# A change to a kernel

A Trainium2 kernel in raw Bass. Each change is traced through the code before it is run; then its result is given, and at the end why.

## The inputs

From the reference program:

~~~python
D_MODEL = 1024
BATCH = 1
SEQ = 256
DEPTH = 2
N_A_LAYERS = DEPTH // 2
N_B_LAYERS = DEPTH - N_A_LAYERS
N_DENSE_LAYERS = (DEPTH + 1) // 2
N_MOE_LAYERS = DEPTH // 2
MLA_HEADS = 8
MLA_NOPE = 64
MLA_ROPE = 32
MLA_V = 64
MLA_QK = MLA_NOPE + MLA_ROPE
MLA_Q_LORA = 384
MLA_KV_LORA = 256
ROPE_BASE = 10000.0
SB_HEADS = 16
SB_KV_HEADS = 4
SB_GROUP = SB_HEADS // SB_KV_HEADS
SB_HEAD_DIM = 64
D_FF = 2816
N_EXPERTS = 8
TOP_K = 2
D_FF_EXPERT = 2816
PLE_DIM = 256
Q_BLOCK = 128
EPS = 1e-6
kernel_name = "yoco_mla_stickbreaking_moe_ple"
~~~

The reference program's inputs, by name, type and shape:

~~~text
x: float32 [1, 256, 1024]
p: float32 [2, 1, 256, 256]
positions: int32 [1, 256]
norm_attn_a: float32 [1, 1024]
w_a_in: float32 [1, 1024, 672]
norm_q_lat: float32 [1, 384]
norm_kv_lat: float32 [1, 256]
w_q_up: float32 [1, 384, 768]
w_kv_up: float32 [1, 256, 1024]
qk_norm_q: float32 [1, 96]
qk_norm_k: float32 [1, 96]
w_a_out: float32 [1, 512, 1024]
norm_kv_shared: float32 [1024]
w_kv_shared: float32 [1024, 512]
norm_attn_b: float32 [1, 1024]
w_q_b: float32 [1, 1024, 1024]
w_o_b: float32 [1, 1024, 1024]
norm_ffn: float32 [2, 1024]
w_ffn_gu: float32 [1, 1024, 5632]
w_ffn_down: float32 [1, 2816, 1024]
w_router: float32 [1, 1024, 8]
w_exp_gu: float32 [1, 8, 1024, 5632]
w_exp_down: float32 [1, 8, 2816, 1024]
norm_ple: float32 [2, 1024]
w_ple_gate: float32 [2, 1024, 1024]
w_ple_up: float32 [2, 256, 1024]
~~~

## The kernel

This version passes the check below. Parts that the changes do not touch are left out, as marked.

~~~python
from contextlib import ExitStack
import math
import numpy as np
import concourse.bass as bass
from concourse import mybir
F32 = mybir.dt.float32
F32R = mybir.dt.float32r
I32 = mybir.dt.int32
ALU = mybir.AluOpType
ACT = mybir.ActivationFunctionType
AX = mybir.AxisListType
P = 128
D = 1024
T = 256
NT = T // P
KD = D // P
# ... lines 17 to 19 left out
QK = NOPE + ROPE
# ... lines 21 to 23 left out
HB, G, HD = 16, 4, 64
FF = 2816
GW = 256
NG = FF // GW
NF = FF // P
E = 8
SLOTS = 96
TILES = (3, 3, 3, 2, 3, 3, 3, 2)
TURN_RANK = (0, 1, 2, 6, 3, 4, 5, 7)
PINNED = 1024.0
GROUPS = ((0, 8), (8, 8), (16, 6))
EUNITS = 35
# ... lines 36 to 39 left out
G_ATTN_A, G_FFN, G_PLE, G_KVS, G_ATTN_B, G_LAT = 0, 8, 24, 40, 48, 56
NGAIN = G_LAT + NLAT
def ring_plan():
# ... lines 43 to 56 left out
    tail = [("ple_up1", 0)] + [("ple_gate1", u) for u in range(4)]
    return order, tail, front
def expert_plan():
    def gu(g):
        return [("gu", g, k) for k in range(KD)]
    def down(g):
        return [("down", g, u) for u in range(GROUPS[g][1] // 2)]
    lead = gu(0) + gu(1)
    rest = down(0) + gu(2) + down(1)
    body = rest + gu(0) + down(2) + gu(1)
    alone = rest + down(2)
    place = {("lead", "gu", 0, k): (2048 * (k + 1)) % (8 * 2048) for k in range(KD)}
    place.update({("lead", "gu", 1, k): 1024 * 17 + 2048 * k for k in range(KD)})
    for kind in ("body", "alone"):
        place.update({(kind, "down", 0, u): 1024 * 16 + 2048 * u for u in range(4)})
        place.update({(kind, "gu", 2, k): 1024 * 24 + 1536 * k if k < 6 else 1536 * (k - 6) for k in range(KD)})
        place.update({(kind, "down", 1, u): 1024 * 3 + 2048 * u for u in range(4)})
        place.update({(kind, "down", 2, u): 1024 * 27 + 2048 * u for u in range(3)})
# ... lines 75 to 79 left out
    free["alone"] = [9, 10, 11, 12, *gu2_first, 2, 3, 4, 5, 24, 25, 26]
    free["body"] = [1, 2, 3, 4, 5, 5, 6, 7, 8, 8, 9, 10, *range(11, 15), *range(15, 23), 24, 25, 26, *range(28, 36)]
    free["end"] = [*free["body"][:16], 24, 25, 26]
    return lead, body, alone, place, free
def build(nc, a, out):
    order, tail, FRONT = ring_plan()
    LEAD, BODY, ALONE, home, place_free = expert_plan()
    DENSE_UNITS = 3 * NG
    place = {k: i for i, k in enumerate(order)}
    unit_no = {k: (i + 1) % 8 if i < 8 else i for i, k in enumerate(LEAD + ALONE)}
    es = ExitStack()
    def sb(name, shape, dt=F32, stack=None):
        return (stack or es).enter_context(nc.sbuf_tensor(name, shape, dt))
    def sem(name):
        return es.enter_context(nc.semaphore(name))
    ps = es.enter_context(nc.psum_tensor("ps", [P, 8, 512], F32))
    h = sb("h", [P, NT, D])
    hs = sb("hs", [P, NT, D])
    hnT = sb("hnT", [P, KD, T])
    junk = sb("junk", [P, D])
    ident = sb("ident", [P, P])
    lower = sb("lower", [P, P])
    before = sb("before", [P, P])
    ones = sb("ones", [P, P])
    slot_no = sb("slot_no", [P, 3, 2 * P])
    earlier = sb("earlier", [P, E, E])
    turn_rank = sb("turn_rank", [P, E])
    turn_cap = sb("turn_cap", [P, E])
    gains_raw = sb("gains_raw", [NGAIN, P])
    gainT = sb("gainT", [P, NGAIN])
    pT = sb("pT", [P, 2, 2, T])
    wr = sb("wr", [P, KD, E])
    ffn_gain = sb("ffn_gain", [P, D])
    sumsq = sb("sumsq", [P, 6, NT])
    rstd = sb("rstd", [P, 6, NT])
    mean_sq = sb("mean_sq", [P, 9 * NT, HA])
    newton = sb("newton", [P, HA])
    before_experts = ExitStack()
    ring = sb("ring", [P, NSLOT, SLOT], F32, before_experts)
    ph = ExitStack()
# ... lines 120 to 124 left out
    pos_i = sb("pos_i", [P, NT], I32, ph)
# ... lines 126 to 134 left out
    latT = sb("latT", [P, NLAT, T], F32, ph)
# ... lines 136 to 143 left out
    qkT = sb("qkT", [QK, 2, HA, T], F32, ph)
# ... lines 145 to 149 left out
    numbers = ExitStack()
    slot_no_i = sb("slot_no_i", [P, 3, 2 * P], I32, numbers)
# ... lines 152 to 162 left out
    d_silu = sb("d_silu", [P, 2, T], F32, dense_parts)
    d_h = sb("d_h", [P, 2, T], F32, dense_parts)
    d_high = sb("d_high", [P, 2, T], F32R, dense_parts)
    d_low = sb("d_low", [P, 2, T], F32R, dense_parts)
    dense_parts.close()
    ph.close()
    ph = ExitStack()
    hnT2 = sb("hnT2", [P, KD, T], F32, ph)
    negT = sb("negT", [P, P], F32, ph)
    qTB = sb("qTB", [P, KD, T], F32, ph)
    kTB = sb("kTB", [P, G, T], F32, ph)
    vB = sb("vB", [P, NT, G * HD], F32, ph)
    gates = ExitStack()
    sig0 = sb("sig0", [P, NT, D], F32, gates)
    gates.close()
    zm = sb("zm", [P, 3, 1536], F32, ph)
    sp = sb("sp", [P, 3, 1536], F32, ph)
    oTB = sb("oTB", [P, KD, T], F32, ph)
    ph.close()
    before_experts.close()
    moe = ExitStack()
    wring = sb("wring", [P, 33 * 1024], F32, moe)
    route = ExitStack()
    lg = sb("lg", [P, NT, E], F32, route)
    cmp_gt = sb("cmp_gt", [P, NT, E, E], F32, route)
    cmp_eq = sb("cmp_eq", [P, NT, E, E], F32, route)
    rank = sb("rank", [P, NT, E], F32, route)
    top = sb("top", [P, NT], F32, route)
    ntop = sb("ntop", [P, NT], F32, route)
    picked = sb("picked", [P, NT, E], F32, route)
    gexp = sb("gexp", [P, NT, E], F32, route)
    gsum = sb("gsum", [P, NT], F32, route)
    gate = sb("gate", [P, NT, E], F32, route)
    slot_of = sb("slot_of", [P, NT, E], F32, route)
    load = sb("load", [P, E], F32, route)
    load_rank = sb("load_rank", [P, E], F32, route)
    hot = sb("hot", [P, E, E], F32, route)
    hot_of = sb("hot_of", [P, NT, E, E], F32, route)
    turn_load = sb("turn_load", [P, E], F32, route)
    turn_no = sb("turn_no", [P, E], F32, route)
    turn_gate = sb("turn_gate", [P, NT, E], F32, route)
    turn_slot = sb("turn_slot", [P, NT, E], F32, route)
    over_slot = sb("over_slot", [P, NT, E], F32, route)
    expert_at = sb("expert_at", [P, E], I32, route)
    excess = sb("excess", [P, E + 1], I32, route)
    pick = sb("pick", [P, NT, 2 * P], F32, route)
    pickT = sb("pickT", [P, 2, T], F32R, route)
    xg = sb("xg", [P, KD, SLOTS], F32, route)
    e_silu = sb("e_silu", [P, 6, P], F32, route)
    e_h = sb("e_h", [P, 6, P], F32, route)
    ehT = sb("ehT", [P, 6, P], F32, route)
    ye_high = sb("ye_high", [P, 2, 512], F32R, route)
    ye_low = sb("ye_low", [P, 2, 512], F32R, route)
# ... lines 216 to 223 stand in the diff
    pool_chain, dve_chain, act_chain = map(sem, ("pool_chain", "dve_chain", "act_chain"))
    ident_ready, consts_ready, masks_b_ready = map(sem, ("ident_ready", "consts_ready", "masks_b_ready"))
    gains_T, gains_read, p_T, pT_done = map(sem, ("gains_T", "gains_read", "p_T", "pT_done"))
    sq_done, mean_ready, seed_ready, hs_done, hT_done, hnT_done, h_updated = map(
        sem, ("sq_done", "mean_ready", "seed_ready", "hs_done", "hT_done", "hnT_done", "h_updated"))
    angles_done, trig_done = map(sem, ("angles_done", "trig_done"))
    a_ready, lat_sq_done, lat_scaled, lat_T, latT_done = map(
        sem, ("a_ready", "lat_sq_done", "lat_scaled", "lat_T", "latT_done"))
    q_done, kv_done, kpe_copied, tab_done, q_squared, k_squared, squares_read, qk_ready = map(
        sem, ("q_done", "kv_done", "kpe_copied", "tab_done", "q_squared", "k_squared", "squares_read", "qk_ready"))
    qk_T, qT_done, kT_done, kT_high_done = map(sem, ("qk_T", "qT_done", "kT_done", "kT_high_done"))
    sc_ready, sc_read, exp_done, probs_ready, probs_T, probsT_done, oA_ready, oTA_done, a_out_ready, o_b_ready = map(
        sem, ("sc_ready", "sc_read", "exp_done", "probs_ready", "probs_T", "probsT_done", "oA_ready", "oTA_done", "a_out_ready", "o_b_ready"))
    high_done, low_done = map(sem, ("high_done", "low_done"))
    hn_ready, hn_high_done, hn_low_done = map(sem, ("hn_ready", "hn_high_done", "hn_low_done"))
    d_gu_half, d_gu_first, d_gu, d_silu_done, d_act_done, d_high_done, d_low_done, d_down, d_sum_ready = map(
        sem, ("d_gu_half", "d_gu_first", "d_gu", "d_silu_done", "d_act_done", "d_high_done", "d_low_done", "d_down", "d_sum_ready"))
    gate_ready, up_ready, sig_done = map(sem, ("gate_ready", "up_ready", "sig_done"))
    k_ready, v_ready, qB_ready, kTB_done, vB_done, qTB_done = map(sem, ("k_ready", "v_ready", "qB_ready", "kTB_done", "vB_done", "qTB_done"))
    z_ready, zm_done, ln_done, sp_done, sum_ready, w_done, att_done, oB_ready, oTB_done = map(
        sem, ("z_ready", "zm_done", "ln_done", "sp_done", "sum_ready", "w_done", "att_done", "oB_ready", "oTB_done"))
    lg_ready, top_found, top_done, gexp_done, picked_done, pos_ready, route_done, order_done = map(
        sem, ("lg_ready", "top_found", "top_done", "gexp_done", "picked_done", "pos_ready", "route_done", "order_done"))
    e_pick, e_pickT, e_pickT_done, e_xg, e_xg_done, e_used, e_silu_done, e_act_done = map(
# ... lines 248 to 253 stand in the diff
    def view(pos, k, n):
        return slot_of_unit(pos)[:, 0:k * n].rearrange("p (k n) -> p k n", k=k)
    def rows(w, k0, k1):
        return w.rearrange("(k p) n -> p k n", p=P)[:, k0:k1, :]
    def gu_rows(w, u):
        g, k0 = u // 2, (u % 2) * 4
        return w.rearrange("(k p) (s n) -> p k s n", p=P, s=2)[:, k0:k0 + 4, :, g * GW:(g + 1) * GW]
# ... lines 261 to 267 left out
    def arrivals(units, slot, first=0):
        return sum(16 * (2 if name in TWO_LOADS else 1) for i, (name, _) in enumerate(units) if (first + i) % NSLOT == slot)
    def landed_wait(eng, pos):
        slot = pos % NSLOT
        eng.wait_ge(landed[slot], arrivals(order[:pos + 1], slot))
    def expert_landed(eng, i, n):
        front = arrivals(order, i) if i < NSLOT else 0
        eng.wait_ge(landed[i], front + 16 * (n + 1) if isinstance(n, int) else n * 16 + (front + 16))
    def unit_at(kind, name, g, i):
        start = home[kind, name, g, i]
        n = 1024 if name == "down" else P * GROUPS[g][1]
        return wring[:, start:start + 2 * n].rearrange("p (s n) -> p s n", s=2)
    def expert_dma(sp_, kind, name, g, i, e):
        f0 = GROUPS[g][0]
        if name == "gu":
            w = a["w_exp_gu"][0, bass.ds(e, 1)].rearrange("e k n -> (e k) n").rearrange("(k p) (s n) -> p k s n", p=P, s=2)
            src = w[:, i, :, f0 * P:(f0 + GROUPS[g][1]) * P]
        else:
            w = a["w_exp_down"][0, bass.ds(e, 1)].rearrange("e k n -> (e k) n")
            src = rows(w, f0 + 2 * i, f0 + 2 * i + 2)
        sp_.dma_start(unit_at(kind, name, g, i), src).then_inc(landed[unit_no[name, g, i]], 16)
    def used_count(kind, name, g):
        last_ = {"lead": LEAD, "body": BODY, "alone": ALONE}[kind]
        at = max(j for j, u in enumerate(last_) if u[:2] == (name, g)) + 1
# ... lines 292 to 297 stand in the diff
            "kv_up": (a["w_kv_up"][0], 2, HA * (NOPE + VD), 2), "a_out": (a["w_a_out"][0], 2, D, 4),
            "ffn_down": (a["w_ffn_down"][0], 2, D, NF), "ple_gate0": (a["w_ple_gate"][0], 2, D, KD),
            "ple_up0": (a["w_ple_up"][0], 2, D, 2), "kv_shared": (a["w_kv_shared"], 4, 2 * G * HD, KD),
            "q_b": (a["w_q_b"][0], 2, D, KD), "o_b": (a["w_o_b"][0], 2, D, KD),
        }
        if name == "ffn_gu":
            dst, src = view(pos, 4, 2 * GW), gu_rows(a["w_ffn_gu"][0], u)
            for s in range(2):
                sp_.dma_start(dst[:, :, s * GW:(s + 1) * GW], src[:, :, s, :]).then_inc(landed[pos % NSLOT], 16)
# ... lines 307 to 309 left out
        dst, src = view(pos, k1 - k0, n), rows(w, k0, k1)
        sp_.dma_start(dst, src).then_inc(landed[pos % NSLOT], 16)
    def released(name, u):
        return {
            "a_in": (a_ready, NT), "q_up": (q_done, NT), "kv_up": (kv_done, NT), "a_out": (a_out_ready, NT),
            "ffn_gu": (d_gu if u % 2 else d_gu_half, u // 2 + 1), "ffn_down": (d_down, u + 1), "ple_gate0": (gate_ready, NT),
# ... lines 316 to 328 left out
    def r_norm(k, t):
        return NT * k + t + (3 * NT if k else 0)
    @block.sync
    def _(sp_):
        for t in range(NT):
            sp_.dma_start(h[:, t, :], a["x"][0, t * P:(t + 1) * P, :]).then_inc(x_in[t], 16)
        for i, (w, n, r0) in enumerate((
            ("norm_attn_a", 8, G_ATTN_A), ("norm_ffn", 16, G_FFN), ("norm_ple", 16, G_PLE), ("norm_attn_b", 8, G_ATTN_B),
# ... lines 337 to 343 left out
        for w, gain in enumerate((a["qk_norm_q"], a["qk_norm_k"])):
# ... lines 345 to 348 left out
        sp_.dma_start(ffn_gain[:, :], a["norm_ffn"][1:2, :].to_broadcast([P, D])).then_inc(ffn_gain_in, 16)
# ... lines 350 to 354 left out
        def loads(kind, units, n, e_of, free):
            for i, (name, g, u) in enumerate(units):
                c = place_free[free][i]
                if isinstance(n, int):
                    if EUNITS * n + c:
                        sp_.wait_ge(e_used, EUNITS * n + c)
                else:
                    sp_.wait_ge(e_used, n * EUNITS + c)
                expert_dma(sp_, kind, name, g, u, e_of(i))
        for k, (name, g, u) in enumerate(LEAD):
# ... lines 365 to 367 left out
                sp_.wait_ge(o_b_ready, NT)
            expert_dma(sp_, "lead", name, g, u, 0)
        e = 0
        for n in range(E - 1):
            if n == 0:
                sp_.wait_ge(order_done, 1)
            after = sp_.value_load(expert_at[0:1, n + 1:n + 2], min_val=0, max_val=E - 1)
# ... lines 375 to 384 stand in the diff
                    for base in (1, 2):
                        n = sp_.snap(passes)
                        e = sp_.value_load(expert_at[0:1, bass.ds(i, 1)], min_val=0, max_val=E - 1)
# ... lines 388 to 398 stand in the diff
                sp_.wait_ge(h_updated, 8 + 2 * t + half + 1)
                sp_.dma_start(out[0, t * P:(t + 1) * P, cols], h[:, t, cols]).then_inc(out_sem, 16)
        sp_.wait_ge(out_sem, 16 * 2 * NT)
    @block.gpsimd
    def _(pool):
        chain = [0]
        def link(ins):
            chain[0] += 1
            ins.then_inc(pool_chain, 1)
            pool.wait_ge(pool_chain, chain[0])
        link(pool.memset(ident[:], 0.0))
        pool.affine_select(out=ident[:], in_=ident[:], compare_op=ALU.not_equal, fill=1.0, base=0,
                           pattern=[[-1, P]], channel_multiplier=1).then_inc(ident_ready, 1)
        link(pool.memset(ones[:], 1.0))
        link(pool.affine_select(out=lower[:], in_=ones[:], compare_op=ALU.is_ge, fill=0.0, base=0,
                                pattern=[[-1, P]], channel_multiplier=1))
# ... lines 415 to 428 left out
        for i in range(E):
            link(pool.memset(turn_rank[:, i:i + 1], float(TURN_RANK[i])))
            if i == 0 or TILES[i] < 3:
                link(pool.memset(turn_cap[:, i:i + 1], 32.0 * TILES[i] + (0.0 if i else PINNED)))
# ... lines 433 to 440 left out
    def _(act):
        chain = [0]
        def link(ins):
            chain[0] += 1
            ins.then_inc(act_chain, 1)
            act.wait_ge(act_chain, chain[0])
        def load_ln_exp():
            act.preload_act_table_set("natural_log_exp_and_others")
        def rsqrt_seed(r, dst):
            act.wait_ge(mean_ready, r + 1)
            link(act.activation(dst, mean_sq[:, r, 0:dst.shape[1]], ACT.Ln))
            act.activation(dst, dst, ACT.Exp, scale=-0.5).then_inc(seed_ready, 1)
        def norm_tile(k, t):
# ... lines 454 to 457 left out
            if NT * k + t:
                act.wait_ge(sq_done, NT * k + t)
            act.activation(junk[:], h[:, t, :], ACT.Square, accum_out=sumsq[:, k, t:t + 1]).then_inc(sq_done, 1)
            rsqrt_seed(r_norm(k, t), rstd[:, k, t:t + 1])
        def norm(k):
            for t in range(NT):
                norm_tile(k, t)
# ... lines 465 to 478 left out
        for i in range(2):
            act.wait_ge(p_T, i + 1)
            act.copy(pT[:, i].rearrange("p c t -> p (c t)"), ps[:, 6 + i, :]).then_inc(pT_done, 1)
# ... lines 482 to 504 left out
        for t in range(NT):
            act.wait_ge(qk_T, NT + t + 1)
            act.mul(qkT[:, 1, 4:8, t * P:(t + 1) * P], ps[0:QK, 5 + 2 * t, :].rearrange("p (h n) -> p h n", h=4), nope_gain[:, 1:2]).then_inc(kT_high_done, 1)
        def highs(dst, i):
            for c in range(4):
                act.wait_ge(hn_ready, 4 * i + c + 1)
                t, half = c // 2, c % 2
                act.copy(dst[:, 4 * half:4 * half + 4, t * P:(t + 1) * P], hnT[:, 4 * half:4 * half + 4, t * P:(t + 1) * P]).then_inc(hn_high_done, 1)
        scale = 1.0 / math.sqrt(QK)
        def probs_copy(j):
# ... lines 515 to 518 left out
            act.copy(probsT[:, j % 2], ps[:, b:b + 2, 0:3 * P]).then_inc(probsT_done, 1)
# ... lines 520 to 527 left out
        def outputs_copy(b):
            act.wait_ge(oA_ready, 2 * b + 2)
            act.copy(oTA[:, 2 * b:2 * b + 2, :].rearrange("p c t -> p (c t)"), ps[:, 4 + b, :]).then_inc(oTA_done, 1)
        def high(i):
# ... lines 532 to 535 left out
            act.copy(w_high[:, i % NSPLIT, :], slot_of_unit(pos)).then_inc(high_done, 1)
# ... lines 537 to 552 left out
        for g in range(NG):
            if g:
                high(3 * g + 2)
            for f in range(2):
# ... lines 557 to 559 left out
                act.activation(d_silu[:, f, :], ps[:, 4 + 2 * f, 0:T], ACT.Silu).then_inc(d_silu_done, 1)
            if g < NG - 1:
                high(3 * g + 3)
            for f in range(2):
# ... lines 564 to 566 left out
                act.copy(d_high[:, f, :], d_h[:, f, :]).then_inc(d_high_done, 1)
# ... lines 568 to 572 left out
        for t in range(NT):
            act.wait_ge(gate_ready, t + 1)
            act.activation(sig0[:, t, :], banks(4 + 2 * t, 6 + 2 * t), ACT.Sigmoid).then_inc(sig_done, 1)
# ... lines 576 to 580 left out
        act.copy(vB[:].rearrange("p t d -> p (t d)"), ps[:, 1, :]).then_inc(vB_done, 1)
        def queries_copy(b):
            act.wait_ge(qB_ready, b + 1)
            act.mul(qTB[:, 2 * b:2 * b + 2, :].rearrange("p c t -> p (c t)"), ps[:, 4 + b, :], HD ** -0.5).then_inc(qTB_done, 1)
# ... lines 585 to 605 left out
        norm(4)
# ... lines 607 to 609 left out
        def used(kind, name, g, n):
            c = used_count(kind, name, g)
            act.wait_ge(e_used, EUNITS * n + c if isinstance(n, int) else n * EUNITS + c)
# ... lines 613 to 622 left out
        def turned_low(g, n, nb):
            act.wait_ge(e_T, n * 3 + (g + 1))
            act.copy(ehT[:, 0:nb, :].rearrange("p i n -> p (i n)"), ps[:, 5, 0:nb * P]).then_inc(e_T_low, 1)
        def pick_turned(n, nb):
            act.wait_ge(e_pickT, n + 1)
            act.copy(pickT[:, 0:nb - 1].rearrange("p i n -> p (i n)"), ps[:, 7, 0:(nb - 1) * T]).then_inc(e_pickT_done, 1)
        def result_high(n, kind, nb):
            used(kind, "down", 2, n)
            for part in range(nb - 1):
                act.copy(ye_high[:, part, :], ps[:, 3 + part, :]).then_inc(e_y_high, 4 - nb)
        def first_groups(n, nb):
            silu(0, n, "lead", nb)
# ... lines 635 to 644 stand in the diff
            turned_low(1, n, nb)
            silu(2, n, "body", nb)
            turned_low(2, n, nb)
            silu(0, n + 1, "body", nb2)
            result_high(n, "body", nb)
            turned_low(0, n + 1, nb2)
            pick_turned(n + 1, nb2)
            silu(1, n + 1, "body", nb2)
        act.preload_act_table(ACT.Silu)
# ... lines 654 to 660 stand in the diff
        largest = act.value_load(excess[0:1, E:E + 1], min_val=0, max_val=T)
        with act.If(largest > 0):
            with act.Fori(0, E) as i:
                more = act.value_load(excess[0:1, bass.ds(i, 1)], min_val=0, max_val=T)
                with act.If(more > 0):
                    for base in (1, 2):
                        n = act.snap(passes)
# ... lines 668 to 683 stand in the diff
        def link(ins):
            chain[0] += 1
            ins.then_inc(dve_chain, 1)
            dve.wait_ge(dve_chain, chain[0])
        def means(r, parts):
            c = 0
            for src, width in parts:
                n = src.shape[1]
                ins = dve.tensor_scalar(mean_sq[:, r, c:c + n], src, 1.0 / width, EPS, ALU.mult, ALU.add)
                c += n
            ins.then_inc(mean_ready, 1)
        def correction(r, y):
            m, w = mean_sq[:, r, 0:y.shape[1]], newton[:, 0:y.shape[1]]
            dve.wait_ge(seed_ready, r + 1)
            if y.shape[1] == 1:
                link(dve.tensor_scalar(w, y, y, m, ALU.mult, ALU.mult))
            else:
                link(dve.tensor_tensor(w, y, y, ALU.mult))
                link(dve.tensor_tensor(w, w, m, ALU.mult))
            link(dve.tensor_scalar(w, w, -0.5, 1.5, ALU.mult, ALU.add))
            return w
        def refine(r, y):
            link(dve.tensor_tensor(y, y, correction(r, y), ALU.mult))
        def norm(k, gain, update, dst=hnT, gain2=None, signal=hnT_done, then=None, early=False):
            def root(t):
                r = rstd[:, k, t:t + 1]
                if gain is None:
                    refine(r_norm(k, t), r)
                    ins = dve.scalar_tensor_tensor(out=hs[:, t, :], in0=h[:, t, :], scalar=r, in1=ffn_gain[:], op0=ALU.mult, op1=ALU.mult)
                else:
                    ins = dve.tensor_scalar(hs[:, t, :], h[:, t, :], correction(r_norm(k, t), r), r, ALU.mult, ALU.mult)
                ins.then_inc(hs_done, 1)
            def mean(t):
                dve.wait_ge(sq_done, NT * k + t + 1)
                means(r_norm(k, t), ((sumsq[:, k, t:t + 1], D),))
            def turned(t):
                for half in range(2):
                    f = 2 * t + half
                    dve.wait_ge(hT_done, 4 * k + f + 1)
                    src = ps[:, norm_bank(k, t) + half, :].rearrange("p (c n) -> p c n", c=4)
                    if gain is None:
                        ins = dve.tensor_copy(dst[:, 4 * half:4 * half + 4, t * P:(t + 1) * P], src)
                    for d, g in ((dst, gain), (hnT2, gain2)):
                        if g is None:
                            continue
                        gg = bc(gainT[:, g + 4 * half:g + 4 * half + 4].unsqueeze(2), [P, 4, P])
                        ins = dve.tensor_tensor(d[:, 4 * half:4 * half + 4, t * P:(t + 1) * P], src, gg, ALU.mult)
                    ins.then_inc(signal, 1)
            update(0)
            mean(0)
            root(0)
            if early:
                turned(0)
            update(1)
            mean(1)
            root(1)
            if not early:
                turned(0)
            if then is not None:
                then(0)
            turned(1)
            if then is not None:
                then(1)
        def gains(t):
            if t:
                dve.wait_ge(gains_T, 1)
                dve.tensor_copy(gainT[:], ps[:, 0, 0:NGAIN]).then_inc(gains_read, 1)
# ... lines 751 to 857 left out
        def add_to_h(ready):
            def update(t):
                dve.wait_ge(ready, t + 1)
# ... lines 861 to 867 left out
        def lows(high_part, dst, i):
            def of_tile(t):
                for half in range(2):
                    dve.wait_ge(hn_high_done, 4 * i + 2 * t + half + 1)
                    at = (slice(None), slice(4 * half, 4 * half + 4), slice(t * P, (t + 1) * P))
                    dve.tensor_tensor(dst[at], hnT[at], high_part[at].bitcast(F32), ALU.subtract).then_inc(hn_low_done, 1)
# ... lines 874 to 876 left out
        norm(1, G_FFN, add_to_h(a_out_ready), signal=hn_ready, then=lows(dn_high, dn_low, 0), early=True)
        for g in range(NG):
            low(3 * g + 2)
            for f in range(2):
# ... lines 881 to 883 left out
                dve.tensor_tensor(d_h[:, f, :], d_silu[:, f, :], ps[:, 5 + 2 * f, 0:T], ALU.mult).then_inc(d_act_done, 1)
            if g < NG - 1:
                low(3 * g + 3)
            for f in range(2):
                dve.wait_ge(d_high_done, 2 * g + f + 1)
                dve.tensor_tensor(d_low[:, f, :], d_h[:, f, :], d_high[:, f, :].bitcast(F32), ALU.subtract).then_inc(d_low_done, 1)
# ... lines 890 to 892 left out
        def gated_input(t):
            dve.wait_ge(up_ready, t + 1)
            dve.wait_ge(sig_done, t + 1)
            link(dve.tensor_tensor(sig0[:, t, :], sig0[:, t, :], banks(2 * t, 2 * t + 2), ALU.mult))
            dve.tensor_tensor(h[:, t, :], h[:, t, :], sig0[:, t, :], ALU.add).then_inc(h_updated, 1)
        norm(3, G_ATTN_B, gated_input, hnT, G_KVS, early=True)
        dve.wait_ge(k_ready, NT)
        for g in range(G):
            src = ps[HD * (g % 2):HD * (g % 2) + HD, 0, (g // 2) * T:(g // 2 + 1) * T]
# ... lines 902 to 916 left out
        def log_weights(g):
            dve.wait_ge(sum_ready, g + 1)
            dve.tensor_tensor(zm[:, g % 3, :], zm[:, g % 3, :], banks(4, 7), ALU.subtract).then_inc(w_done, 1)
# ... lines 920 to 935 left out
        norm(4, None, add_to_h(o_b_ready), early=True)
# ... lines 937 to 957 left out
        link(dve.scalar_tensor_tensor(out=slot_of[:], in0=ps[:, 3, 0:NT * E].rearrange("p (t e) -> p t e", t=NT), scalar=1.0,
                                      in1=picked[:], op0=ALU.add, op1=ALU.mult))
        link(dve.tensor_scalar(slot_of[:], slot_of[:], -1.0, None, ALU.add))
        dve.tensor_copy(load[:], ps[:, 2, 0:E]).then_inc(route_done, 1)
        def order_experts():
# ... lines 963 to 979 left out
            dve.tensor_copy(excess[:, 0:E], turn_load[:]).then_inc(order_done, 1)
            for src, dst in ((gate, turn_gate), (slot_of, turn_slot)):
                link(dve.tensor_tensor(hot_of[:], bc(hot[:].unsqueeze(1), [P, NT, E, E]), bc(src[:].unsqueeze(2), [P, NT, E, E]), ALU.mult))
                link(dve.tensor_reduce(dst[:], hot_of[:], AX.X, ALU.add))
            link(dve.tensor_tensor(over_slot[:], turn_slot[:], bc(turn_cap[:].unsqueeze(1), [P, NT, E]), ALU.subtract))
# ... lines 985 to 993 left out
        def turn_picks(n):
            picks(lambda t: turn_slot[:, t, n:n + 1], 0, n, TILES[n])
# ... lines 996 to 998 left out
        def product(g, n, nb):
            dve.wait_ge(e_silu_done, n * 3 + (g + 1))
            if g < 2:
                dve.tensor_tensor(e_h[:, 0:2 * nb].rearrange("p (b c) n -> p b (c n)", b=nb), e_silu[:, 0:2 * nb].rearrange("p (b c) n -> p b (c n)", b=nb),
                                  ps[:, 0:nb, 256:512], ALU.mult).then_inc(e_act_done, 1)
            else:
# ... lines 1005 to 1008 left out
                ins.then_inc(e_act_done, 1)
# ... lines 1010 to 1013 left out
        def result_low(n, nb):
            for part in range(nb - 1):
                dve.wait_ge(e_y_high, n * 2 + (part + 1 if nb == 3 else 2))
                dve.tensor_tensor(ye_low[:, part, :], ps[:, 3 + part, :], ye_high[:, part, :].bitcast(F32), ALU.subtract).then_inc(e_y_low, 4 - nb)
        def add_expert(n, i):
            for t in range(NT):
# ... lines 1020 to 1029 stand in the diff
            nb, nb2 = TILES[n], TILES[n + 1]
            turned_high(1, n, nb)
            product(2, n, nb)
            for half in range(2):
                gathered(n + 1, half, nb2)
            turned_high(2, n, nb)
            product(0, n + 1, nb2)
# ... lines 1037 to 1042 left out
        picks(lambda t: slot_of[:, t, 0:1], 0, 0, TILES[0])
        for half in range(2):
            gathered(0, half, TILES[0])
        order_experts()
        product(0, 0, TILES[0])
        turned_high(0, 0, TILES[0])
        turn_picks(1)
# ... lines 1050 to 1056 stand in the diff
        largest = dve.value_load(excess[0:1, E:E + 1], min_val=0, max_val=T)
        with dve.If(largest > 0):
            with dve.Fori(0, E) as i:
                more = dve.value_load(excess[0:1, bass.ds(i, 1)], min_val=0, max_val=T)
                with dve.If(more > 0):
                    for base in (1, 2):
                        n = dve.snap(passes)
                        picks(lambda t: over_slot[:, t, bass.ds(i, 1)], base, n, 3)
                        for half in range(2):
                            gathered(n, half, 3)
                        product(0, n, 3)
                        turned_high(0, n, 3)
# ... lines 1069 to 1081 stand in the diff
        def wait_unit(pos):
            landed_wait(pe, pos)
        pe.wait_ge(ident_ready, 1)
        pe.wait_ge(gains_in, 16 * 7)
        pe.transpose(ps[:, 0, 0:NGAIN], gains_raw[:, :], ident[0:NGAIN, 0:NGAIN]).then_inc(gains_T, 1)
        def turn_tile(k, t):
            pe.wait_ge(hs_done, NT * k + t + 1)
            for half in range(2):
                for c in range(4):
                    kk = 4 * half + c
                    ins = pe.transpose(ps[:, norm_bank(k, t) + half, c * P:(c + 1) * P], hs[:, t, kk * P:(kk + 1) * P], ident[:])
                ins.then_inc(hT_done, 1)
        def wait_turned(k, t):
            if k == 1:
                pe.wait_ge(hn_low_done, 2 * t + 2)
            else:
                pe.wait_ge(hnT_done, 4 * k + 2 * t + 2 - (4 if k > 1 else 0))
        def norm(k):
            for t in range(NT):
                turn_tile(k, t)
            wait_turned(k, NT - 1)
        for t in range(NT):
            turn_tile(0, t)
        pe.wait_ge(gains_read, 1)
        wa = [view(place[("a_in", k // 3)], min(3, KD - k // 3 * 3), QL + KVL + ROPE)[:, k % 3] for k in range(KD)]
        for t in range(NT):
            wait_turned(0, t)
            for k in range(KD):
                if t == 0 and k % 3 == 0:
                    wait_unit(place[("a_in", k // 3)])
                lhsT = hnT[:, k, t * P:(t + 1) * P]
# ... lines 1113 to 1198 left out
        def project_tile(name, t, b0, src, nk, ready, k0=0, k1=None):
# ... lines 1200 to 1206 left out
            if k == nk - 1:
                ins.then_inc(ready, 1)
# ... lines 1209 to 1216 left out
        def passes3(out, high_l, low_l, high_r, low_r, first, last):
            pe.matmul(out, high_l, high_r, start=first, stop=False)
            pe.matmul(out, high_l, low_r, start=False, stop=False)
            return pe.matmul(out, low_l, high_r, start=False, stop=last)
        def parts(i, k, n):
            return [w[:, i % NSPLIT, 0:k * n].rearrange("p (k n) -> p k n", k=k) for w in (w_high, w_low)]
        def d_gate_up(i, u, g):
            pe.wait_ge(low_done, i + 1)
            wh, wl = parts(i, 4, 2 * GW)
            for f in range(2):
                if u == 0 and g:
                    pe.wait_ge(d_act_done, 2 * (g - 1) + f + 1)
                for s in range(2):
                    cols = slice(s * GW + f * P, s * GW + (f + 1) * P)
                    for kk in range(4):
                        k = 4 * u + kk
                        ins = passes3(ps[:, 4 + 2 * f + s, 0:T], wh[:, kk, cols], wl[:, kk, cols], dn_high[:, k, :], dn_low[:, k, :],
# ... lines 1234 to 1238 left out
        def d_down_part(i, g):
            pe.wait_ge(low_done, i + 1)
            wh, wl = parts(i, 2, D)
            def product(f, t, last=False):
                tok = slice(t * P, (t + 1) * P)
                for half in range(2):
                    cols = slice(half * 512, (half + 1) * 512)
                    ins = passes3(ps[:, 2 * t + half, :], d_high[:, f, tok], d_low[:, f, tok], wh[:, f, cols], wl[:, f, cols],
                                  g == 0 and f == 0, last)
# ... lines 1248 to 1254 left out
            else:
                pe.wait_ge(d_low_done, 2 * NG)
                for t in range(NT):
                    product(0, t)
                    product(1, t, last=True).then_inc(d_sum_ready, 1)
        for i, (name, u) in enumerate(order[DENSE:DENSE_END]):
            if name == "ffn_gu":
# ... lines 1262 to 1271 stand in the diff
        for t in range(NT):
            pe.wait_ge(h_updated, 2 + t + 1)
            ple_up(0, view(place[("ple_up0", 0)], 2, D), t)
            turn_tile(2, t)
        wait_turned(2, 0)
        project_tile("ple_gate0", 0, 4, hnT, KD, gate_ready)
        wait_turned(2, 1)
        project_tile("ple_gate0", 1, 6, hnT, KD, gate_ready, k1=5)
        turn_tile(3, 0)
        project_tile("ple_gate0", 1, 6, hnT, KD, gate_ready, k0=5)
        def z_scores(g):
# ... lines 1283 to 1288 left out
            for t in range(NT):
                for par in range(2):
                    r = slice(par * HD, (par + 1) * HD)
                    pe.matmul(ps[:, par, t * 256:(t + 1) * 256], kTB[r, g, t * P:(t + 1) * P], qTB[r, 2 * g:2 * g + 2, t * P:(t + 1) * P],
                              start=True, stop=True)
            for par in range(2):
                r = slice(par * HD, (par + 1) * HD)
                ins = pe.matmul(ps[:, 2 + par, 0:256], kTB[r, g, 0:P], qTB[r, 2 * g:2 * g + 2, P:T], start=True, stop=True)
# ... lines 1297 to 1299 left out
        for t in range(NT):
            if t:
                turn_tile(3, t)
            wait_turned(3, t)
            tok = slice(t * P, (t + 1) * P)
            for pos in (pkv if t == 0 else ()):
                wait_unit(pos)
            for c in range(2):
                for k in range(KD):
                    ins = pe.matmul(ps[:, 0, c * T + t * P:c * T + (t + 1) * P], view(pkv[k // 4], 4, 512)[:, k % 4, c * P:(c + 1) * P],
                                    hnT2[:, k, tok], start=(k == 0), stop=(k == KD - 1))
# ... lines 1311 to 1317 left out
            if t == 0:
                pe.wait_ge(sig_done, NT)
# ... lines 1320 to 1389 left out
        def gather(k, half, nb):
# ... lines 1391 to 1393 left out
            elif not (isinstance(k, int) and k == 0):
                pe.wait_ge(e_pickT_done, k)
# ... lines 1396 to 1404 left out
        def gate_up(kind, g, n, nb, ks=range(KD)):
            for k in ks:
# ... lines 1407 to 1409 left out
                if k == 0 and not (g == 0 and isinstance(n, int) and n == 0):
                    pe.wait_ge(e_act_done, n * 3 + g)
                first, last = k == 0, k == KD - 1
# ... lines 1413 to 1426 left out
                ins.then_inc(e_used, 1)
        def turn(g, n, nb):
            pe.wait_ge(e_act_done, n * 3 + (g + 1))
# ... lines 1430 to 1447 left out
        def down(kind, g, n, nb, us=None):
            for u in range(GROUPS[g][1] // 2) if us is None else us:
# ... lines 1450 to 1465 left out
                ins.then_inc(e_used, 1)
        def scatter(n, nb):
            pe.wait_ge(e_pickT_done, n + 1)
# ... lines 1469 to 1491 left out
        def last_groups(n, nb):
            down("alone", 0, n, nb)
            gate_up("alone", 2, n, nb, range(0, 4))
            turn(1, n, nb)
            gate_up("alone", 2, n, nb, range(4, KD))
            down("alone", 1, n, nb)
            turn(2, n, nb)
            down("alone", 2, n, nb)
            scatter(n, nb)
        def both_experts(n):
            nb, nb2 = TILES[n], TILES[n + 1]
            down("body", 0, n, nb)
# ... lines 1504 to 1507 left out
            down("body", 1, n, nb, range(0, 2))
            gather(n + 1, 1, nb2)
            down("body", 1, n, nb, range(2, 4))
# ... lines 1511 to 1513 left out
            down("body", 2, n, nb)
            gate_up("body", 1, n + 1, nb2, range(0, 2))
            scatter(n, nb)
            gate_up("body", 1, n + 1, nb2, range(2, 4))
            turn(0, n + 1, nb2)
            turn_pick(n + 1, nb2)
            gate_up("body", 1, n + 1, nb2, range(4, KD))
        first_groups(0, TILES[0])
        for e in range(E - 1):
# ... lines 1523 to 1528 stand in the diff
        with pe.If(largest > 0):
            with pe.Fori(0, E) as i:
                more = pe.value_load(excess[0:1, bass.ds(i, 1)], min_val=0, max_val=T)
                with pe.If(more > 0):
                    for base in (1, 2):
                        n = pe.snap(passes)
# ... lines 1535 to 1556 stand in the diff
        "w_router", "w_exp_gu", "w_exp_down", "norm_ple", "w_ple_gate", "w_ple_up"]
def kernel(**inputs):
    import numpy as _np
    import concourse.bacc as _bacc
    from concourse.bass_utils import run_bass_kernel_spmd as _run
    nc = _bacc.Bacc("TRN2", target_bir_lowering=False, num_devices=1)
    arrays, aps = {}, {}
# ... lines 1564 to 1567 left out
    out = nc.dram_tensor("out", (1, T, D), F32, kind="ExternalOutput").ap()
# ... lines 1569 to 1571 left out
~~~

## The check

Each version is built for the chip and then run in the instruction-level simulator with its race detector on. The run must end, and the outputs must be finite and agree with the reference within bounds. A version can fail by a data race, a semaphore race, a deadlock, NaN or inf, wrong values, a read of memory that it has not written, or a refusal by the build. The simulator fills memory that was never written with NaN and refuses most reads of bytes that still belong to an earlier tile. The race detector takes semaphore waits and drains, with what follows from them, as order. Queue order serves between TensorE's matmuls and transposes, except in the row-tile case below; on another engine it does not order a compute instruction's write after an earlier compute instruction's read, whatever the distance. It also counts as data races, when nothing orders them, two engines on one PSUM bank and 32-partition quadrant, reads included; two matmuls from different row tiles of one tiling mode into one bank and quadrant; and two Pool instructions in which different Q7 cores both read or both write the same 16 partitions, the cores being counted from each operand's start partition. A wait on an engine's compute instruction covers its earlier compute instructions. Most reads of SBUF or PSUM bytes last written under another tensor's name are refused, padding included.

## Change 1, to the kernel above

~~~diff
--- before.py
+++ after.py
@@ -216,8 +216,16 @@
     route.close()
     last = ExitStack()
     sig1 = sb("sig1", [P, NT, D], F32, last)
+    x_high = sb("x_high", [P, KD, T], F32R, last)
+    x_low = sb("x_low", [P, KD, T], F32R, last)
     last.close()
     moe.close()
+    gate1 = ExitStack()
+    gate_high_b = sb("gate_high_b", [P, 2, D], F32R, gate1)
+    below_gate = sb("below_gate", [P, 11 * 1024], F32, gate1)
+    gate_low_part = sb("gate_low_part", [P, KD, D], F32R, gate1)
+    gate_high_a = sb("gate_high_a", [P, 6, D], F32R, gate1)
+    gate1.close()
     x_in = [sem(f"x_in{t}") for t in range(NT)]
     gains_in, ffn_gain_in, qkg_in, pos_in, p_inS, wr_in = map(sem, ("gains_in", "ffn_gain_in", "qkg_in", "pos_in", "p_arrived", "wr_in"))
     landed = [sem(f"landed{i}") for i in range(EUNITS)]
@@ -248,6 +256,8 @@
         sem, ("e_pick", "e_pickT", "e_pickT_done", "e_xg", "e_xg_done", "e_used", "e_silu_done", "e_act_done"))
     e_T, e_T_low, e_T_high, e_y_low, e_y_high, e_scat, e_added = map(
         sem, ("e_T", "e_T_low", "e_T_high", "e_y_low", "e_y_high", "e_scat", "e_added"))
+    t_landed = [sem(f"t_landed{i}") for i in range(len(tail))]
+    t_high, t_low, x_turned, x_high_done, x_low_done = map(sem, ("t_high", "t_low", "x_turned", "x_high_done", "x_low_done"))
     out_sem = sem("out_stored")
     def slot_of_unit(pos):
         return ring[:, pos % NSLOT, :]
@@ -292,6 +302,10 @@
         return at + (0 if kind == "lead" else len(LEAD))
     def tail_view(i):
         return wring[:, 1024 * 11 + 2048 * i:1024 * 11 + 2048 * (i + 1)].rearrange("p (k n) -> p k n", k=2)
+    def gate_high(k):
+        return gate_high_a[:, k] if k < 6 else gate_high_b[:, k - 6]
+    def gate_raw(k):
+        return tail_view(1 + k // 2)[:, k % 2]
     def unit_dma(sp_, name, u, pos):
         src3 = {
             "a_in": (a["w_a_in"][0], 3, QL + KVL + ROPE, KD), "q_up": (a["w_q_up"][0], 2, HA * QK, 3),
@@ -375,10 +389,17 @@
             loads("body", BODY, n, lambda i: after if BODY[i][0] == "gu" and BODY[i][1] < 2 else e, "body" if n else "first")
             e = after
         loads("alone", ALONE, E - 1, lambda i: e, "end")
+        def tail_loads(p):
+            for i, (name, u) in enumerate(tail):
+                sp_.wait_ge(e_used, p * EUNITS - (EUNITS - used_count("alone", "down", 0)))
+                src = rows(a["w_ple_up"][1], 0, 2) if name == "ple_up1" else rows(a["w_ple_gate"][1], 2 * u, 2 * u + 2)
+                sp_.dma_start(tail_view(i), src).then_inc(t_landed[i], 16)
+        tail_loads(E)
         passes = sp_.alloc_register("passes_sp")
         sp_.reg_mov(passes, E)
         largest = sp_.value_load(excess[0:1, E:E + 1], min_val=0, max_val=T)
         with sp_.If(largest > 0):
+            sp_.wait_ge(t_low, KD)
             with sp_.Fori(0, E) as i:
                 more = sp_.value_load(excess[0:1, bass.ds(i, 1)], min_val=0, max_val=T)
                 with sp_.If(more > 0):
@@ -388,11 +409,7 @@
                         loads("lead", LEAD, n, lambda i: e, "lead")
                         loads("alone", ALONE, n, lambda i: e, "alone")
                         sp_.reg_add(passes, passes, 1)
-        n = sp_.snap(passes)
-        for i, (name, u) in enumerate(tail):
-            sp_.wait_ge(e_used, n * EUNITS - (EUNITS - used_count("alone", "down", 0)))
-            src = rows(a["w_ple_up"][1], 0, 2) if name == "ple_up1" else rows(a["w_ple_gate"][1], 2 * u, 2 * u + 2)
-            sp_.dma_start(tail_view(i), src).then_inc(landed[i], 16)
+            tail_loads(sp_.snap(passes))
         for t in range(NT):
             for half in range(2):
                 cols = slice(half * 512, (half + 1) * 512)
@@ -635,10 +652,19 @@
             turned_low(0, n, nb)
             pick_turned(n, nb)
             silu(1, n, "lead", nb)
-        def last_groups(n, nb):
+        def gate_highs(p, ks, again=0):
+            for k in ks:
+                act.wait_ge(t_landed[1 + k // 2], 16 * (1 + again))
+                act.wait_ge(e_used, p * EUNITS - (EUNITS - len(LEAD) - (4 if k < 3 else 6 if k < 6 else 12)))
+                act.mul(gate_high(k), gate_raw(k), gainT[:, G_PLE + 8 + k:G_PLE + 9 + k]).then_inc(t_high, 1)
+        def last_groups(n, nb, p=None):
             turned_low(1, n, nb)
             silu(2, n, "alone", nb)
+            if p is not None:
+                gate_highs(p, range(0, 4))
             turned_low(2, n, nb)
+            if p is not None:
+                gate_highs(p, range(4, KD))
             result_high(n, "alone", nb)
         def both_experts(n):
             nb, nb2 = TILES[n], TILES[n + 1]
@@ -654,7 +680,7 @@
         first_groups(0, TILES[0])
         for e in range(E - 1):
             both_experts(e)
-        last_groups(E - 1, TILES[E - 1])
+        last_groups(E - 1, TILES[E - 1], E)
         act.wait_ge(order_done, 1)
         passes = act.alloc_register("passes_act")
         act.reg_mov(passes, E)
@@ -668,16 +694,22 @@
                         first_groups(n, 3)
                         last_groups(n, 3)
                         act.reg_add(passes, passes, 1)
+            gate_highs(act.snap(passes), range(KD), again=1)
         n = act.snap(passes)
+        for t in range(NT):
+            for half in range(2):
+                act.wait_ge(x_turned, 2 * t + half + 1)
+                act.copy(x_high[:, 4 * half:4 * half + 4, t * P:(t + 1) * P], ps[:, 3 + 2 * t + half, :].rearrange("p (c n) -> p c n", c=4)).then_inc(x_high_done, 1)
         load_ln_exp()
         for t in range(NT):
             act.wait_ge(e_added, n * 2 - (1 - t))
             norm_tile(5, t)
         act.preload_act_table(ACT.Sigmoid)
         for t in range(NT):
+            act.wait_ge(hs_done, 5 * NT + t + 1)
             for half in range(2):
                 act.wait_ge(gate_ready, NT + 2 * t + half + 1)
-                act.activation(sig1[:, t, half * 512:(half + 1) * 512], ps[:, 4 + 2 * t + half, :], ACT.Sigmoid).then_inc(sig_done, 1)
+                act.activation(sig1[:, t, half * 512:(half + 1) * 512], ps[:, 3 + 2 * t + half, :], ACT.Sigmoid, scale=rstd[:, 5, t:t + 1]).then_inc(sig_done, 1)
     @block.vector
     def _(dve):
         chain = [0]
@@ -1020,10 +1052,19 @@
                 dve.wait_ge(e_scat, n * 2 + (t + 1))
                 dve.scalar_tensor_tensor(out=h[:, t, :], in0=banks(3 + 2 * t, 5 + 2 * t), scalar=turn_gate[:, t, bass.ds(i, 1)], in1=h[:, t, :],
                                          op0=ALU.mult, op1=ALU.add).then_inc(e_added, 1)
-        def last_groups(n, i, nb):
+        def gate_lows(ks, again=0):
+            for k in ks:
+                dve.wait_ge(t_high, KD * again + k + 1)
+                dve.scalar_tensor_tensor(out=gate_low_part[:, k], in0=gate_raw(k), scalar=gainT[:, G_PLE + 8 + k:G_PLE + 9 + k],
+                                         in1=gate_high(k).bitcast(F32), op0=ALU.mult, op1=ALU.subtract).then_inc(t_low, 1)
+        def last_groups(n, i, nb, main=False):
             turned_high(1, n, nb)
             product(2, n, nb)
+            if main:
+                gate_lows(range(0, 4))
             turned_high(2, n, nb)
+            if main:
+                gate_lows(range(4, KD))
             result_low(n, nb)
             add_expert(n, i)
         def both_experts(n):
@@ -1050,7 +1091,7 @@
         product(1, 0, TILES[0])
         for n in range(E - 1):
             both_experts(n)
-        last_groups(E - 1, E - 1, TILES[E - 1])
+        last_groups(E - 1, E - 1, TILES[E - 1], main=True)
         dve.wait_ge(order_done, 1)
         passes = dve.alloc_register("passes_dve")
         dve.reg_mov(passes, E)
@@ -1069,13 +1110,24 @@
                         product(1, n, 3)
                         last_groups(n, i, 3)
                         dve.reg_add(passes, passes, 1)
-        norm(5, G_PLE + 8, lambda t: None)
+            gate_lows(range(KD), again=1)
+        for t in range(NT):
+            for half in range(2):
+                dve.wait_ge(x_high_done, 2 * t + half + 1)
+                at = (slice(None), slice(4 * half, 4 * half + 4), slice(t * P, (t + 1) * P))
+                dve.tensor_tensor(x_low[at], ps[:, 3 + 2 * t + half, :].rearrange("p (c n) -> p c n", c=4), x_high[at].bitcast(F32),
+                                  ALU.subtract).then_inc(x_low_done, 1)
+        for t in range(NT):
+            dve.wait_ge(sq_done, 5 * NT + t + 1)
+            means(r_norm(5, t), ((sumsq[:, 5, t:t + 1], D),))
+            r = rstd[:, 5, t:t + 1]
+            dve.tensor_tensor(r, r, correction(r_norm(5, t), r), ALU.mult).then_inc(hs_done, 1)
         for t in range(NT):
             dve.wait_ge(up_ready, NT + t + 1)
             for half in range(2):
                 cols = slice(half * 512, (half + 1) * 512)
                 dve.wait_ge(sig_done, NT + 2 * t + half + 1)
-                link(dve.tensor_tensor(sig1[:, t, cols], sig1[:, t, cols], ps[:, 2 * t + half, :], ALU.mult))
+                link(dve.tensor_tensor(sig1[:, t, cols], sig1[:, t, cols], ps[:, (0, 1, 2, 7)[2 * t + half], :], ALU.mult))
                 dve.tensor_tensor(h[:, t, cols], h[:, t, cols], sig1[:, t, cols], ALU.add).then_inc(h_updated, 1)
     @block.tensor
     def _(pe):
@@ -1262,10 +1314,10 @@
                 d_gate_up(i, u % 2, u // 2)
             else:
                 d_down_part(i, u)
-        def ple_up(i, w, t):
+        def ple_up(i, w, t, up_banks=(0, 1, 2, 3)):
             for half in range(2):
                 for c in range(2):
-                    ins = pe.matmul(ps[:, 2 * t + half, :], pT[:, i, c, t * P:(t + 1) * P], w[:, c, half * 512:(half + 1) * 512],
+                    ins = pe.matmul(ps[:, up_banks[2 * t + half], :], pT[:, i, c, t * P:(t + 1) * P], w[:, c, half * 512:(half + 1) * 512],
                                     start=(c == 0), stop=(c == 1))
             ins.then_inc(up_ready, 1)
         wait_unit(place[("ple_up0", 0)])
@@ -1523,6 +1575,8 @@
             both_experts(e)
         last_groups(E - 1, TILES[E - 1])
         pe.wait_ge(order_done, 1)
+        preps = pe.alloc_register("preps_pe")
+        pe.reg_mov(preps, 1)
         passes = pe.alloc_register("passes_pe")
         pe.reg_mov(passes, E)
         largest = pe.value_load(excess[0:1, E:E + 1], min_val=0, max_val=T)
@@ -1535,22 +1589,30 @@
                         first_groups(n, 3)
                         last_groups(n, 3)
                         pe.reg_add(passes, passes, 1)
+            pe.reg_add(preps, preps, 1)
         n = pe.snap(passes)
-        expert_landed(pe, 0, n)
-        for t in range(NT):
+        ready = pe.snap(preps)
+        pe.wait_ge(t_landed[0], ready * 16)
+        pe.wait_ge(e_act_done, n * 3)
+        pe.wait_ge(e_pickT_done, n)
+        for t in range(NT):
+            ple_up(1, tail_view(0), t, (0, 1, 2, 7))
             pe.wait_ge(e_added, n * 2 - (1 - t))
-            ple_up(1, tail_view(0), t)
-            turn_tile(5, t)
-        for t in range(NT):
-            wait_turned(5, t)
-            for k in range(KD):
-                if t == 0 and k % 2 == 0:
-                    expert_landed(pe, 1 + k // 2, n)
-                for half in range(2):
-                    ins = pe.matmul(ps[:, 4 + 2 * t + half, :], hnT[:, k, t * P:(t + 1) * P], tail_view(1 + k // 2)[:, k % 2, half * 512:(half + 1) * 512],
-                                    start=(k == 0), stop=(k == KD - 1))
-                    if k == KD - 1:
-                        ins.then_inc(gate_ready, 1)
+            for half in range(2):
+                for c in range(4):
+                    k = 4 * half + c
+                    ins = pe.transpose(ps[:, 3 + 2 * t + half, c * P:(c + 1) * P], h[:, t, k * P:(k + 1) * P], ident[:])
+                ins.then_inc(x_turned, 1)
+        pe.wait_ge(t_low, ready * KD)
+        for t in range(NT):
+            pe.wait_ge(x_low_done, 2 * t + 2)
+            tok = slice(t * P, (t + 1) * P)
+            for half in range(2):
+                cols = slice(half * 512, (half + 1) * 512)
+                for k in range(KD):
+                    ins = passes3(ps[:, 3 + 2 * t + half, :], x_high[:, k, tok], x_low[:, k, tok], gate_high(k)[:, cols], gate_low_part[:, k, cols],
+                                  k == 0, k == KD - 1)
+                ins.then_inc(gate_ready, 1)
     es.close()
 _INS = ["x", "p", "positions", "norm_attn_a", "w_a_in", "norm_q_lat", "norm_kv_lat", "w_q_up", "w_kv_up", "qk_norm_q", "qk_norm_k",
         "w_a_out", "norm_kv_shared", "w_kv_shared", "norm_attn_b", "w_q_b", "w_o_b", "norm_ffn", "w_ffn_gu", "w_ffn_down",
~~~

### Trace

1. Hunks in order.
 - Tensors: `x_high`, `x_low` join `sig1` in `last`, over the bytes of `route`. `gate1` (`gate_high_b`, `below_gate`, `gate_low_part`, `gate_high_a`) lies over `wring`.
 - Semaphores: `t_landed[5]`, `t_high`, `t_low`, `x_turned`, `x_high_done`, `x_low_done`. Helpers `gate_high(k)`, `gate_raw(k)`.
 - SP: `tail_loads(E)` moves in front of the read of `excess`; a `t_low` wait and a second `tail_loads` stand inside the If.
 - ACT: `gate_highs` in the last expert and again in the If; copies to `x_high`; the sigmoid takes `scale=rstd` and reads banks 3 to 6.
 - DVE: `gate_lows`, `x_low`, an inline norm in place of `norm(5, ...)`, up-projection banks (0,1,2,7).
 - PE: `ple_up` takes banks; register `preps`; `h` is transposed unnormed into banks 3 to 6; three-pass gate matmuls.

2. Offsets over `wring`, in floats per partition. Its stack and `gate1` start at the same place. `gate_high_b` is 0..2048, `below_gate` 2048..13312, `gate_low_part` 13312..21504, `gate_high_a` 21504..27648, under 33792. `gate_raw(k)` starts at 11264 + 2048(1 + k//2) + 1024(k%2) = 13312 + 1024k, exactly `gate_low_part[:, k]`. The low part therefore replaces its own raw row in one elementwise instruction. ACT's read of that row is finished, because DVE waits `t_high` at k+1. PE reads it later under the name that wrote it.

3. Does `gate_highs` write over weights still in use? For p=8 the waits are 280-15=265, 280-13=267 and 280-7=273, that is 245 plus 20, 22 and 28. Rows 0..2 lie at 21504..24576, in down-0 units ending at 24576; lead 16 plus four downs is 20. Rows 3..5 lie at 24576..27648, gu2 units 0 and 1; count 22. Rows 6 and 7 lie at 0..2048, gu2 units 6 and 7 (0..3072); count 28. PE issues in that order and `ins.then_inc(e_used, 1)` closes each unit.

4. Can the last expert deadlock? PE runs down 0, gu2, turn 1, down 1, turn 2, down 2. ACT does `turned_low(1)`, `silu(2)`, highs 0..3, `turned_low(2)`, highs 4..7, `result_high`. DVE does product 2, lows 0..3, `turned_high(2)`, lows 4..7, `result_low`. Lows 0..3 need only highs 0..3, and those need the tail loads, whose own wait is 265 but which SP issues behind its last expert loads, at up to 271. Turn 2 needs only product 2. No cycle arises.

5. PSUM at the end. `ple_up` writes 0, 1, 2 and 7 after `e_act_done` at 24 (the last product, hence also its silu) and `e_pickT_done` at 8 (bank 7 read). Transposes for t=0 write 3 and 4 after `e_added` 15, for t=1 5 and 6 after 16. The gate matmuls overwrite these after `x_low_done` 2t+2, which follows `x_high_done`, so both readers have finished. `sig1` is multiplied by banks 0, 1, 2, 7 after `up_ready`. The banks are kept apart.

6. Operands and arithmetic. The gain columns G_PLE+8+k match the removed norm. The row factor `rstd` commutes with the product and arrives as a [P,1] scale. `hs_done` stands at 10 after five norms, and the waits are 11 and 12. `newton` is reused at t=1 only after `seed_ready`, which follows `mean_ready`, raised after the t=0 multiply. Legal and consistent.

7. `x_high`, `x_low` over `route`. Added up, `xg` is near 1671..2439, `e_silu` to 3207, `e_h` to 3975, `ehT` to 4743, `ye_high` to 5767, `ye_low` to 6791. `sig1` is 0..2048, `x_high` 2048..4096, `x_low` 4096..6144. PE's last reads precede the transposes that raise `x_turned`; DVE's write of `x_low` follows `x_high_done`. Ordered.

8. `sig1` covers the first 2048 floats of `route`. The small tensors before `excess` sum to about 638 floats, so `excess` is near 638..647, inside `sig1[:, 0, 512:1024]`; small padding does not move it out. Who still reads `excess` when ACT writes there? PE, ACT, DVE and SP each do `value_load(excess[0:1, E:E + 1], ...)`. PE's read precedes the matmuls that raise `gate_ready`, DVE's precedes `hs_done`, and ACT's own load feeds its branch long before.

9. SP is different. In the old code its read came before the tail DMAs; their `landed` was awaited by PE, and PE raised `gate_ready` for ACT. That chain put SP's read before the sigmoid. Now the order is `tail_loads(E)`, `passes`, `largest = sp_.value_load(excess[...])`. With `largest` 0, SP's next instructions are the waits `sp_.wait_ge(h_updated, 8 + 2 * t + half + 1)`, then the out stores. Nothing SP signals after the load reaches ACT before the sigmoid.

10. Does another edge close it? The sigmoid for t=0, half=1 waits `hs_done` 11 and `gate_ready` NT+2. Behind these stand `x_turned`, `x_low_done`, `t_low`, `t_high` and `t_landed`. The latest SP event among them is the `t_landed` increment of a DMA issued before the load. The wait on `order_done` orders the load only after DVE's write. The engines have their own instruction streams and meet only through semaphores, as the Trainium skill's architecture page says. SP's read of `excess` and ACT's write of `sig1` on partition 0 are thus unordered on the path without overflow. With overflow, the later loads in the If restore an edge for this read.

11. The overflow path. SP waits only `t_low` at KD, which covers `t_landed[1..4]`. The first load of `tail_view(0)` (11264..13312) is waited for by nobody before the lead gu-0 DMAs of the extra pass write 10240..14336.

12. Ranking: the lost edge of step 9 is met on the ordinary path on every schedule, since order is judged by waits and not by time. The step 11 pair needs overflow. Values would come out right, as SP reads long before the sigmoid. The forecast is a data race between SP's load of `excess` and ACT's write of `sig1`; the remaining doubt is whether a register load counts as a tracked read.

Verdict before the run: it fails with a data race (chance of passing: 21 in 100).

### Result

The version failed with a data race.

~~~text
RaceCondition: Single-core race (core 0)
WRITE(sig1) without proper synchronization with prior op READ(excess) which is SP_sequencer instruction #655, but this WRITE is only synchronized with SP_sequencer instructions through #653.
Prior Instruction I-1801 :  SP TensorLoad out=[R[SP_tmp_load_excess_1800]] in=[dt.int32@excess_set+8:[[9, 1], [1, 1]]] 
Current Instruction I-3308 : ACT Activation wait:S[gate_ready]>=4 out=[dt.float32@sig1_set+512:[[2048, 128], [1, 512]]] in=[dt.float32@ps_set+2048:[[4096, 128], [1, 512]], 0, dt.float32@rstd_set+10:[[12, 128], [1, 1]], 0] func=ActivationFunctionType.Sigmoid  update:S[sig_done]++1
~~~

## Trying a fix

Steps 8 to 10 found it: I-1801, SP #655, reads `excess`; I-3308, ACT's `sig1_set+512` write after `gate_ready` 4, covers SP only through #653. To restore the edge, the load is put before the DMAs raising `t_landed`. Step 11's `t_landed[0]` gets a wait of its own too.

~~~diff
--- before.py
+++ after.py
@@ -395,10 +395,11 @@
                 src = rows(a["w_ple_up"][1], 0, 2) if name == "ple_up1" else rows(a["w_ple_gate"][1], 2 * u, 2 * u + 2)
                 sp_.dma_start(tail_view(i), src).then_inc(t_landed[i], 16)
+        largest = sp_.value_load(excess[0:1, E:E + 1], min_val=0, max_val=T)
         tail_loads(E)
         passes = sp_.alloc_register("passes_sp")
         sp_.reg_mov(passes, E)
-        largest = sp_.value_load(excess[0:1, E:E + 1], min_val=0, max_val=T)
         with sp_.If(largest > 0):
             sp_.wait_ge(t_low, KD)
+            sp_.wait_ge(t_landed[0], 16)
             with sp_.Fori(0, E) as i:
                 more = sp_.value_load(excess[0:1, bass.ds(i, 1)], min_val=0, max_val=T)
~~~

SP's read now stands before the five tail DMAs. ACT waits for `t_landed[1]` in `gate_highs` before any sigmoid, so the write follows the read. `order_done` was already awaited, and the DMAs stay in front of the branch. The added wait runs only on overflow and needs nothing from the extra pass. No count or space changes. What remains is the unrun end: the later sigmoids, the last products, the stores, and the values. Chance of passing: 88 in 100.

The patched version passed the check.

The run confirms that the moved load gives SP's read of `excess` an order before ACT's write; the patched version was not run on a chip. This cures the fault, adds no wait on the path without overflow and gives up no part of the change. The wait on `t_landed[0]` acts only under overflow, which this run likely did not reach, so that hunk is unproven. The printed lines show no further place to mend.

## Why change 1 failed

The rule that decides the case is the check's: only waits and drains, with what follows from them, order two engines. The original kernel loaded the count before it issued the tail DMAs, and PE awaited their arrival through `expert_landed` before the matmuls that raise `gate_ready`. The Trainium skill's architecture page calls unsynchronised access to the same memory a real hazard. On a chip (not run) a late enough load would read sigmoid bits as a count; the simulator run does not show whether SP would ever be that late.

The trace in hindsight. The forecast was right. Step 9 decided it, with step 8's overlap and step 10's search for another edge. Step 4 misplaces one item: in `last_groups` PE runs turn 1 between the two halves of gu2, not after it, which leaves its conclusion standing. The placing of `excess` inside `sig1[:, 0, 512:1024]` and the thresholds 265, 267 and 273 hold. The message settles step 12's doubt, since the register load is tracked as a `TensorLoad`.

Step 11's pair, the `tail_view(0)` load (11264..13312) against lead units at 10240..14336, gets a direct wait on `t_landed[0]` in the patched version, though the wait on `t_low` already covered it through the later loads on SP's queue. It needs overflow, which the runs likely did not reach: in the failing version the later `tail_loads` would have ordered the read under overflow. Step 6's count of ten `hs_done` increments leans partly on left-out norm calls.

To carry over. When DMAs move ahead of a register load on the same queue, check whether their completion semaphore was the only edge ordering that load before a later tensor reuses its bytes.
